# A change to a kernel

A Trainium2 kernel in raw Bass. Each change is traced through the code before it is run; then its result is given, and at the end why.

## The inputs

From the reference program:

~~~python
D_MODEL = 1024
BATCH = 1
SEQ = 512
DEPTH = 2
CHUNK = 64
D_FF = 2816
FFN_RES = 0.5
D_CONV = D_MODEL // 2
CONV_A_WIDTH = 31
N_HEADS_B = 8
HEAD_DIM = 64
D_ATTN = N_HEADS_B * HEAD_DIM
Q_BLOCK = 128
CONV_C_WIDTH = 3
D_SHORT = D_MODEL
N_EVEN = (DEPTH + 1) // 2
N_ODD = DEPTH // 2
D_IN_EVEN = 2 * D_CONV + 3 * D_ATTN + N_HEADS_B
D_IN_ODD = 3 * D_SHORT
EPS = 1e-6
kernel_name = "hybrid_conformer_fox_shortconv_trunk"
_drawn_inputs = setup_inputs
def setup_inputs(seed: int = 0) -> dict:
    key = jax.random.key(seed)
    ks = iter(jax.random.split(key, 32))
    f32 = jnp.float32
    def nrm(shape, fan_in):
        return jax.random.normal(next(ks), shape, f32) * (fan_in ** -0.5)
    def gain(shape):
        return 1.0 + 0.02 * jax.random.normal(next(ks), shape, f32)
    return {
        "x": jax.random.normal(next(ks), (BATCH, SEQ, D_MODEL), f32),
        "ffn1_norm": gain((DEPTH, D_MODEL)),
        "ffn1_w_gate": nrm((DEPTH, D_MODEL, D_FF), D_MODEL),
        "ffn1_w_up": nrm((DEPTH, D_MODEL, D_FF), D_MODEL),
        "ffn1_w_down": nrm((DEPTH, D_FF, D_MODEL), D_FF),
        "mix_norm": gain((DEPTH, D_MODEL)),
        "ffn2_norm": gain((DEPTH, D_MODEL)),
        "ffn2_w_gate": nrm((DEPTH, D_MODEL, D_FF), D_MODEL),
        "ffn2_w_up": nrm((DEPTH, D_MODEL, D_FF), D_MODEL),
        "ffn2_w_down": nrm((DEPTH, D_FF, D_MODEL), D_FF),
        "ev_w_in": nrm((N_EVEN, D_MODEL, D_IN_EVEN), D_MODEL),
        "ev_b_f": jax.random.uniform(next(ks), (N_EVEN, N_HEADS_B), f32, 1.0, 5.0),
        "ev_conv_w": nrm((N_EVEN, CONV_A_WIDTH, D_CONV), CONV_A_WIDTH),
        "ev_conv_b": 0.01 * jax.random.normal(next(ks), (N_EVEN, D_CONV), f32),
        "ev_conv_norm": gain((N_EVEN, D_CONV)),
        "ev_q_norm": gain((N_EVEN, HEAD_DIM)),
        "ev_k_norm": gain((N_EVEN, HEAD_DIM)),
        "ev_w_out": nrm((N_EVEN, D_CONV + D_ATTN, D_MODEL), D_CONV + D_ATTN),
        "od_w_in": nrm((N_ODD, D_MODEL, D_IN_ODD), D_MODEL),
        "od_conv_w": nrm((N_ODD, CONV_C_WIDTH, D_SHORT), CONV_C_WIDTH),
        "od_w_out": nrm((N_ODD, D_SHORT, D_MODEL), D_SHORT),
    }
def setup_inputs(seed=0):
    import zlib
    import numpy as np
    out = dict(_drawn_inputs(seed))
    spreads = {}
    factors = {'ffn1_norm': 3.495,
     'ffn2_norm': 4.824,
     'ev_conv_b': 5.274,
     'ev_conv_norm': 4.657,
     'ev_q_norm': 8.0,
     'ev_k_norm': 8.0}
    for name, (base, spread) in spreads.items():
        noise = np.random.default_rng([zlib.crc32(name.encode()), seed]).standard_normal(out[name].shape)
        drawn = base * np.exp(spread * noise) if base else spread * noise
        out[name] = __import__('jax').numpy.asarray(drawn.astype(out[name].dtype))
    for name, factor in factors.items():
        out[name] = (out[name] * factor).astype(out[name].dtype)
    return out
~~~

## The kernel

This version passes the check below. Parts that the changes do not touch are left out, as marked.

~~~python
import math
from contextlib import ExitStack
import concourse.bass as bass
from concourse import mybir
P = 128
BANKS = 8
EPS = 1e-6
MASKED = -1.0e30
class Phase:
    def __init__(self, kind, units, row_tiles, **more):
        self.kind, self.units, self.row_tiles = kind, units, row_tiles
        self.groups = units // 4
        self.norm = more.get("norm")
        self.next_norm = more.get("next_norm")
        self.gate = more.get("gate")
        self.source = more.get("source")
        self.weights = more.get("weights")
        self.factor = more.get("factor", 1.0)
        self.next = None
def plan(phases):
    unit = pair = gate_act = h = 0
    for n, ph in enumerate(phases):
        ph.unit0, ph.pair0, ph.act0, ph.h0, ph.pair_end = unit, pair, gate_act, h, pair
# ... lines 24 to 33 left out
def trunk(nc, t_in, out):
    f32, f32r = mybir.dt.float32, mybir.dt.float32r
    ACT, ALU, AX = mybir.ActivationFunctionType, mybir.AluOpType, mybir.AxisListType
    x_in = t_in["x"]
    _, S, D = x_in.shape
    FF = t_in["ffn1_w_gate"].shape[2]
    CONV = t_in["ev_conv_w"].shape[2]
    TAPS = t_in["ev_conv_w"].shape[1]
    TAPS_C = t_in["od_conv_w"].shape[1]
    HEADS = t_in["ev_b_f"].shape[1]
    HD = t_in["ev_q_norm"].shape[1]
    ATT = HEADS * HD
    KD, KF, TB = D // P, FF // P, S // P
    CB, AB = CONV // P, ATT // P
    HALF = KF // 2
    QK = 2 * AB
    w = {k: v[0] if v.shape[0] == 1 else v for k, v in t_in.items() if k.startswith(("ev_w", "od_w"))}
    def swiglu(name, layer, norm, next_norm):
        return [
            Phase("pair", 2 * KF, KD, norm=norm, gate="silu",
                  weights=(t_in[name + "_w_gate"][layer], 0, t_in[name + "_w_up"][layer], 0)),
            Phase("resid", 2 * KD, HALF, next_norm=next_norm, source="h", factor=0.5,
                  weights=t_in[name + "_w_down"][layer]),
        ]
# ... lines 58 to 71 left out
    A_GATE, VP, A_OUT = phases[2], phases[4], phases[5]
    LAST = phases[-1]
    base = -(-nc.sbuf_base // 64) * 64
    end = [base]
    def room(nbytes):
        at = end[0]
        end[0] += -(-nbytes // 32) * 32
        return at
    def at(name, shape, dt, offset):
        return nc.alloc_sbuf_tensor_at(name, shape, dt, offset=offset)
    def own(name, shape, dt=f32):
        return at(name, shape, dt, room(4 * math.prod(shape[1:])))
    ROW = 4 * S
    SLOT = P * HALF
    x = own("x", [P, KD, S])
    XG = room(2 * KD * ROW)
    xg_hi, xg_lo = at("xg_hi", [P, KD, S], f32r, XG), at("xg_lo", [P, KD, S], f32r, XG + KD * ROW)
    H = room(2 * KF * ROW)
# ... lines 90 to 93 left out
    GATE, ACTED, SCALED, HID = room(2 * ROW), room(2 * ROW), room(ROW), room(ROW)
    gate = at("gate", [P, 2, S], f32, GATE)
    acted = at("acted", [P, 2, S], f32, ACTED)
    scaled = at("scaled", [P, S], f32, SCALED)
# ... lines 98 to 101 left out
    WIDE = 2 * P
    ident, ones = own("ident", [P, P]), own("ones", [P, P])
    ident_r, mask_r = own("ident_r", [P, P], f32r), own("mask_r", [P, P + WIDE], f32r)
    GAINS = 6 * KD
    GAIN_COL = [(n % 3 * 2 + n // 3) * KD for n in range(6)]
    FIRST = 2 * KD
    V_CB, V_CN, V_OD = GAINS, GAINS + CB, GAINS + 2 * CB
    V_Q = V_OD + TAPS_C * KD
    NVEC = V_Q + 2
# ... lines 111 to 127 left out
    VAT = H + 4 * AB * ROW
    v_hi, v_lo = at("v_hi", [P, TB, ATT], f32r, VAT), at("v_lo", [P, TB, ATT], f32r, VAT + TB * ATT * 4)
    wf_hi, wf_lo = at("wf_hi", [P, KD, P], f32r, VAT), at("wf_lo", [P, KD, P], f32r, VAT + KD * P * 4)
    CAT = VAT + 2 * TB * ATT * 4
# ... lines 132 to 134 left out
    AIN = CAT + 2 * KD * ROW
    a_in = at("a_in", [P, CB, S], f32, AIN)
# ... lines 137 to 142 left out
    NORM_AT = H + (AB + 2) * ROW
# ... lines 144 to 148 left out
    head_fan = [at(f"head_fan{n}", [2 * HEADS, AB, P], f32, off) for n, off in enumerate((VAT + 2 * KD * P * 4, AIN))]
    qk_nrm = at("qk_nrm", [P, 2, S], f32, ACTED)
    lf = [at(f"lf{i}", [HEADS, S], f32, H + (AB + i) * ROW) for i in range(4)]
    NPROD = 4
# ... lines 153 to 157 left out
    HALF_ROWS = [TB, TB // 2]
    PT = [XG + 2 * sum(HALF_ROWS) * WIDE * 4 * par for par in range(2)]
# ... lines 160 to 163 left out
    NPR = 8
    PROBS_B = PT[1] + 2 * sum(HALF_ROWS) * WIDE * 4
# ... lines 166 to 174 left out
    DVE_TILES, ACT_TILES = [0, 2], [1, 3]
    TAPS_A, TAPS_QK = [0, 4, 3, 4, 4, 4, 4, 4], [2, 2, 4, 2, 4, 1, 4, 4]
    assert sum(TAPS_A) + sum(TAPS_QK[:2]) == TAPS
    TAPS_T = 1
    ACT_TAPS_A, ACT_TAPS_QK, ACT_TAPS_V, ACT_TAPS_T = [3, 3, 4, 3], [2, 3, 4, 4, 4, 4, 4, 4], [4, 4, 4], 2
    assert sum(ACT_TAPS_A) + sum(ACT_TAPS_QK) + sum(ACT_TAPS_V) + 4 * ACT_TAPS_T == TAPS * len(ACT_TILES)
    HEAD_ORDER = [half * AB + j for j in range(AB) for half in range(2)]
    CUM_AT = 6
    V_FANS = [(1, 2), (2, 1), (3, 1)]
    Q_ORDER = [TB - 1, TB - 2, 1, 0]
    TILES = HEADS * TB
    PAIRS = TILES // 2
    CHUNKS = PAIRS // 2
    INV_AT, TURN_AT, PT_AT, PV_AT, OUT_AT = 1, 2, 3, 5, 8
    STEPS = TB * (AB - 1) + OUT_AT + 2
    NEXT_SPLIT = (12, 14)
    def every(t, offset, period, count):
        n = (t - offset) // period
        return n if t >= offset and (t - offset) % period == 0 and n < count else None
    def tile_of(i):
        return 2 * (i // (2 * TB)) + i % 2, Q_ORDER[i // 2 % TB]
    def probs(i, n):
        return (probs_a, probs_b)[i // 4 % 2][:, i % 4, 0:n]
    A_SQ, A_SUM = [4, 6, 8, 14], PAIRS
    assert sorted(Q_ORDER) == list(range(TB))
    MERGE_AT = (STEPS - 4, STEPS - 3)
    SILU_AT = [(0, 2), (0, 3), (1, 0), (1, 1)]
    SRC = {"h": (h_hi, h_lo), "y": (y_hi, y_lo)}
    def raws(ap):
        return ap.bitcast(f32)
    with ExitStack() as ctx:
        bank = [ctx.enter_context(nc.psum_tensor(f"bank{i}", [P, S], f32)) for i in range(BANKS)]
        def sem(name):
            return ctx.enter_context(nc.semaphore(name))
# ... lines 209 to 223 left out
        gate_scaled, gate_acted, gate_ready, pair_out = (
            sem("gate_scaled"), sem("gate_acted"), sem("gate_ready"), sem("pair_out"))
        hhi_ready, hlo_ready = sem("hhi_ready"), sem("hlo_ready")
        step = sem("step")
        wf_cleared, wfhi_ready, wflo_ready, f_done = (
            sem("wf_cleared"), sem("wfhi_ready"), sem("wflo_ready"), sem("f_done"))
        col_done, col_ready = sem("col_done"), sem("col_ready")
        lf_abs, lf_exp, lf_log, cum_ready = (
            sem("lf_abs"), sem("lf_exp"), sem("lf_log"), sem("cum_ready"))
        cum_cleared, cumhi_ready, cumlo_ready = sem("cum_cleared"), sem("cumhi_ready"), sem("cumlo_ready")
        a_rstd, conv_moved, v_done = sem("a_rstd"), sem("conv_moved"), sem("v_done")
        inv_ready, probs_ready = sem("inv_ready"), sem("probs_ready")
        pt_cleared = sem("pt_cleared")
        fan_ready, rsel_ready, rsel_step = sem("fan_ready"), sem("rsel_ready"), sem("rsel_step")
        qk_out, qk_sq, qk_sum = sem("qk_out"), sem("qk_sq"), sem("qk_sum")
        qk_mean, qk_root, qk_rstd, qk_fanned = sem("qk_mean"), sem("qk_root"), sem("qk_rstd"), sem("qk_fanned")
        qk_scaled, qkhi_ready, qklo_ready = sem("qk_scaled"), sem("qkhi_ready"), sem("qklo_ready")
# ... lines 241 to 245 left out
        conv_done, a_sq, a_added, a_sum = sem("conv_done"), sem("a_sq"), sem("a_added"), sem("a_sum")
# ... lines 247 to 254 left out
        def out_unit(g, u):
            return g % 2 * 4 + u, CB if g < 2 else 0
        def unit_view(ph, tensor, slot):
            if ph.kind == "v":
                return tensor[:, slot, 0:2 * ATT].rearrange("p (k n) -> p k n", k=2)
            return tensor[:, slot, 0:ph.row_tiles * P].rearrange("p (k n) -> p k n", k=ph.row_tiles)
        @block.sync
        def _(sp):
            def load(ph, g, u):
# ... lines 264 to 285 left out
                else:
                    sp.wait_ge(wlo_ready, g * 4 + (ph.unit0 + u - 3))
                sp.dma_start(unit_view(ph, raw, u), src).then_inc(w_arrived[u], 16)
            def load_vectors():
                for n, name in enumerate(("mix_norm", "ffn2_norm")):
# ... lines 291 to 308 left out
            QD = D // len(x_arrived)
# ... lines 310 to 330 left out
        def _(pool):
# ... lines 332 to 335 left out
            pool.affine_select(out=ident[:, :], in_=ident[:, :], compare_op=ALU.not_equal, fill=1.0, base=0,
                               pattern=[[-1, P]], channel_multiplier=1).then_inc(consts_ready, 1)
            pool.memset(head_sel[:, :, :], 0.0).then_inc(sel_ready, 1)
            pool.wait_ge(sel_ready, 1)
# ... lines 340 to 346 left out
            pool.affine_select(out=mask_r[:, P:2 * P], in_=raws(mask_r[:, P:2 * P]), compare_op=ALU.is_ge,
                               fill=MASKED, base=0, pattern=[[-1, P]], channel_multiplier=1).then_inc(sel_ready, 1)
            def add_squares(norm):
                if norm:
                    pool.wait_ge(ssq_done, norm)
                    pool.memset(sq_sum[:, :], 0.0).then_inc(sq_cleared, 1)
                pool.wait_ge(sq_cleared, norm + 1)
                with pool.Fori(0, KD // 2) as g:
                    for half in range(2):
                        pool.wait_ge(sq_ready, g * 2 + (KD * norm + half + 1))
                        pool.tensor_tensor(sq_sum[:, :], sq_sum[:, :], sq[:, half, :], ALU.add)\
                            .then_inc(sq_added, 1)
                        pool.wait_ge(sq_added, g * 2 + (KD * norm + half + 1))
            pool_taps = [0]
            def add_taps(n):
                for m in range(pool_taps[0], min(pool_taps[0] + n, TAPS * len(ACT_TILES))):
                    b, shift = ACT_TILES[m // TAPS], m % TAPS
                    if shift == 0:
                        continue
                    p = m - m // TAPS - 1
                    pool.wait_ge(tap_made, m + 1)
                    if p:
                        pool.wait_ge(tap_added, p)
                    pool.tensor_tensor(conv[:, b, shift:S], conv[:, b, shift:S], tap_prod[:, p % NPROD, 0:S - shift],
                                       ALU.add).then_inc(tap_added, 1)
                pool_taps[0] += n
            def gates(ph):
                pool.wait_ge(rstd_ready, ph.norm + 1)
                n = ph.units // 2
                def one(f, par):
                    src = gate if ph.gate == "none" else acted
                    if ph.gate == "none":
                        pool.wait_ge(gate_scaled, f + (ph.pair0 + 1))
                    else:
                        pool.wait_ge(gate_acted, f + (ph.act0 + 1))
                    if not isinstance(f, int) or ph.pair0 + f > 0:
                        pool.wait_ge(pair_out, f + ph.pair0)
                    pool.tensor_tensor(scaled[:, :], src[:, par, :], rstd[:, :], ALU.mult).then_inc(gate_ready, 1)
                one(0, 0)
                one(1, 1)
                if ph is A_GATE:
                    for f in range(2, n):
                        one(f, f % 2)
                        add_taps(ACT_TAPS_A[2 * f - 4])
                        add_taps(ACT_TAPS_A[2 * f - 3])
                else:
                    with pool.Fori(1, n // 2) as g:
                        for par in range(2):
                            one(g * 2 + par, par)
            for ph in phases:
# ... lines 397 to 405 left out
                    with pool.Fori(0, KD) as f:
                        pool.wait_ge(conv3_done, f + 1)
                        tile = c_out[:, bass.ds(f, 1), :]
                        pool.tensor_tensor(tile, tile, rstd[:, :].unsqueeze(1), ALU.mult).then_inc(y_gated, 1)
                if ph is A_GATE:
                    pool.wait_ge(pair_out, ph.pair0 + CB)
                    for n in range(2):
                        pool.memset(head_fan[n][:, :, :], 0.0).then_inc(fan_ready, 1)
                    pool.wait_ge(fan_ready, 2)
                    for n in range(2):
                        for half in range(2):
                            view = head_fan[n][:, half::2, :].rearrange("r j (a c) -> r j a c", a=2)
                            pool.affine_select(out=view, in_=view, compare_op=ALU.not_equal, fill=1.0,
                                               base=-2 * (half * AB + n * AB // 2),
                                               pattern=[[-2, AB // 2], [-1, 2], [0, HD]], channel_multiplier=1)\
                                .then_inc(fan_ready, 1)
                    pool.wait_ge(fan_ready, 6)
                    pool.wait_ge(rstd_ready, 2)
                    pool.wait_ge(gate_acted, ph.act0 + CB)
                    pool.memset(raws(row_sel[:, :, :]), 0.0).then_inc(rsel_step, 1)
                    for n, off in enumerate(range(0, P, 32)):
                        pool.wait_ge(rsel_step, n + 1)
                        done = rsel_ready if off == P - 32 else rsel_step
                        pool.affine_select(out=row_sel[:, :, :], in_=raws(row_sel[:, :, :]), compare_op=ALU.not_equal,
                                           fill=1.0, base=-off, pattern=[[-1, HEADS], [0, P]],
                                           channel_multiplier=1).then_inc(done, 1)
                    for n in range(QK):
                        add_taps(ACT_TAPS_QK[n])
                        if n == CUM_AT - 1:
                            pool.memset(raws(cum_r[:, :]), 0.0).then_inc(cum_cleared, 1)
                            pool.memset(raws(ncum_r[:, :]), 0.0).then_inc(cum_cleared, 1)
                if ph is VP:
                    add_taps(sum(ACT_TAPS_V))
                    pool.wait_ge(unit_done, ph.unit0 + ph.units)
                    for par in range(2):
# ... lines 441 to 444 left out
                    for t in range(STEPS):
# ... lines 446 to 453 left out
                        if t in A_SQ[1:]:
# ... lines 455 to 459 left out
                            pool.tensor_tensor(sq_sum[:, :], first, sq[:, b % 2, :], ALU.add).then_inc(a_added, 1)
                    pool.wait_ge(a_rstd, 1)
                    for b in range(CB):
                        pool.tensor_tensor(conv[:, b, :], conv[:, b, :], rstd[:, :], ALU.mult).then_inc(a_scaled, 1)
# ... lines 464 to 468 left out
        def _(act):
            act.dma_start(first_rows[:, :], t_in["ffn1_norm"].rearrange("l (k p) -> (l k) p", p=P))\
                .then_inc(first_arrived, 16)
            def split_hi(ph, g, u):
# ... lines 473 to 482 left out
                else:
                    act.wait_ge(w_arrived[u % 4], g * 16 + 16 * (i // 4 + 1))
                    act.wait_ge(unit_done, g * 4 + (i - 1))
                act.activation(w_hi[:, u % 2, 0:n], raw[:, u % 4, 0:n], ACT.Copy).then_inc(whi_ready, 1)
            def new_x(j, half, norm):
                act.wait_ge(x_new, j + (KD * norm + 1))
                if not isinstance(j, int) or KD * norm + j >= 2:
                    act.wait_ge(sq_added, j + (KD * norm - 1))
                one = bass.ds(j, 1)
                act.activation(xg_hi[:, one, :], x[:, one, :], ACT.Copy, scale=vec[:, bass.ds(j + GAIN_COL[norm], 1)])\
                    .then_inc(xhi_ready, 1)
                act.activation(sq[:, half:half + 1, :], x[:, one, :], ACT.Square).then_inc(sq_ready, 1)
            def norm_root(ready, n, mean, out_root, done):
                act.wait_ge(ready, n)
                act.activation(out_root, mean, ACT.Sqrt).then_inc(done, 1)
            def pair(ph):
                def group(g):
                    first = isinstance(g, int) and g == 0
                    for u in range(4):
# ... lines 502 to 506 left out
                        if ph is A_GATE and first and u == 3:
                            act.wait_ge(wf_arrived, 32)
                            act.wait_ge(wf_cleared, 2)
                            act.activation(wf_hi[:, :, 0:HEADS], wf_raw[:, :, :], ACT.Copy).then_inc(wfhi_ready, 1)
                        if first and u == 0:
                            norm_root(mean_ready, ph.norm + 1, mean_sq[:, :], root[:, :], root_ready)
                            split_hi(ph, g, 3)
                        if u % 2 == 0 and ph.gate != "none":
                            func = ACT.Silu if ph.gate == "silu" else ACT.Sigmoid
                            act.wait_ge(gate_scaled, f + (ph.pair0 + 1))
                            if not first:
                                act.wait_ge(gate_ready, f + (ph.pair0 - 1))
# ... lines 519 to 525 left out
            def run_groups(ph, group):
                peeled = 2 if ph is LAST else 1
                for g in range(min(peeled, ph.groups)):
                    group(g)
                if ph.groups - 1 > peeled:
                    with act.Fori(peeled, ph.groups - 1) as g:
                        group(g)
                if ph.groups > peeled:
                    group(ph.groups - 1)
            def resid(ph):
                per_tile = 2 if ph.row_tiles == HALF else 1
                def group(g):
                    for u in range(4):
                        split_hi(ph, g, u + 2)
                        if u % per_tile == per_tile - 1 and ph.next_norm is not None:
                            j = g * (4 // per_tile) + u // per_tile
                            new_x(j, (u // per_tile) % 2, ph.next_norm)
                        if ph is LAST and u % 2 == 1:
                            send(g * 2 + u // 2 - 1, 1 - u // 2)
# ... lines 545 to 549 left out
            def merge(ph):
                for g in range(ph.groups):
                    for u in range(4):
                        split_hi(ph, g, u + 2)
                        if (g, u) in SILU_AT:
                            conv_silu(SILU_AT.index((g, u)))
                        if g >= 2:
                            tile = out_unit(g, u)[0]
                            new_x(tile, tile % 2, ph.next_norm)
# ... lines 559 to 573 left out
            def conv_taps(n):
                for m in range(act_taps[0], min(act_taps[0] + n, TAPS * len(ACT_TILES))):
                    b, shift = ACT_TILES[m // TAPS], m % TAPS
                    k = TAPS - 1 - shift
                    wk = conv_w[:, k * CB + b:k * CB + b + 1]
                    if shift == 0:
                        act.wait_ge(pair_out, A_GATE.pair0 + b + 1)
                        act.activation(conv[:, b, :], a_in[:, b, :], ACT.Identity, scale=wk,
                                       bias=vec[:, V_CB + b:V_CB + b + 1]).then_inc(tap_made, 1)
                        continue
                    p = m - m // TAPS - 1
                    if p >= NPROD:
                        act.wait_ge(tap_added, p - NPROD + 1)
                    act.activation(tap_prod[:, p % NPROD, 0:S - shift], a_in[:, b, 0:S - shift], ACT.Copy,
                                   scale=wk).then_inc(tap_made, 1)
                act_taps[0] += n
            def qk_high(n):
                t = HEAD_ORDER[n]
                dst = q_hi if t < AB else k_hi
                act.wait_ge(qk_scaled, n + 1)
                act.activation(dst[:, t % AB, :], qk_nrm[:, n % 2, :], ACT.Copy,
                               scale=qk_gain[:, t // AB:t // AB + 1]).then_inc(qkhi_ready, 1)
            def norm_squares(b, n):
                if n >= 2:
                    act.wait_ge(a_added, n - 1)
                act.activation(sq[:, n % 2, :], conv[:, b, :], ACT.Square).then_inc(a_sq, 1)
            def conv_silu(b):
                act.wait_ge(a_scaled, b + 1)
                act.activation(a_act[b][:, :], conv[:, b, :], ACT.Silu,
                               scale=vec[:, V_CN + b:V_CN + b + 1]).then_inc(a_acted, 1)
                act.wait_ge(a_acted, b + 1)
                act.activation(cat_hi[:, b, :], a_act[b][:, :], ACT.Copy).then_inc(ahi_ready, 1)
            def attention(ph):
                for t in range(STEPS):
# ... lines 608 to 616 left out
                    if 0 <= t - PT_AT < PAIRS:
                        for i in (2 * (t - PT_AT), 2 * (t - PT_AT) + 1):
# ... lines 619 to 623 left out
                            act.activation(pt_hi[par][chunk % 2][:, 0:qb + 1, c0:c0 + P],
                                           bank[4 + par][:, 0:(qb + 1) * P].rearrange("p (k q) -> p k q", q=P),
                                           ACT.Copy).then_inc(pthi_ready, 1)
                    if t < PAIRS:
                        for i in (2 * t, 2 * t + 1):
# ... lines 629 to 638 left out
                    if t in A_SQ:
                        n = A_SQ.index(t)
                        if n < 2:
                            act.wait_ge(conv_done, 1)
                            act.wait_ge(tap_added, (TAPS - 1) * n)
                        elif n == 2:
                            act.wait_ge(tap_added, (TAPS - 1) * 2)
                        else:
                            act.wait_ge(conv_done, 2)
                        norm_squares((0, 1, 3, 2)[n], n)
                    if t == A_SUM + 1:
                        norm_root(am_ready, 1, a_mean[:, :], a_root[:, :], ar_ready)
            act.wait_ge(consts_ready, 3)
            act.activation(ident_r[:, :], ident[:, :], ACT.Copy).then_inc(identr_ready, 1)
            act.wait_ge(first_ready, 1)
            new_x(0, 0, 0)
# ... lines 655 to 660 left out
            for ph in phases:
# ... lines 662 to 667 left out
                elif ph.kind == "single":
                    for i in range(ph.units):
                        split_hi(ph, i // 4, i % 4 + 2)
                        act.wait_ge(y_out, i + 1)
                        act.activation(y_hi[:, i, :], hid[:, :], ACT.Copy).then_inc(yhi_ready, 1)
                elif ph.kind == "qk":
                    act.wait_ge(vec_ready, 2)
                    act.activation(qk_gain[:, 0:1], vec[:, V_Q:V_Q + 1], ACT.Copy, scale=1.0 / math.sqrt(HD))\
                        .then_inc(qgain_ready, 1)
                    act.activation(qk_gain[:, 1:2], vec[:, V_Q + 1:V_Q + 2], ACT.Copy).then_inc(qgain_ready, 1)
                    for i in range(ph.units):
                        if i == AB + 1:
                            norm_root(qk_mean, 1, h_mean[:, :], h_root[:, :], qk_root)
                        split_hi(ph, i // 4, i % 4 + 2)
                        act.wait_ge(qk_out, i + 1)
                        if i >= 4:
                            act.wait_ge(qk_sum, i - 3)
                        act.activation(qk_sq_at[i % 4], qk_raw[:, i, :], ACT.Square).then_inc(qk_sq, 1)
                        if i == 1:
                            act.wait_ge(conv_done, 1)
                            act.activation(bank[7][:, :], a_in[:, DVE_TILES[1], :], ACT.Copy).then_inc(conv_moved, 1)
                        if i == 1:
                            act.wait_ge(lf_abs, 1)
                            act.activation(lf[2][:, :], lf[1][:, :], ACT.Exp, scale=-1.0).then_inc(lf_exp, 1)
                            act.wait_ge(lf_exp, 1)
                            act.activation(lf[3][:, :], lf[2][:, :], ACT.Ln, bias=1.0).then_inc(lf_log, 1)
                        if i == CUM_AT:
                            act.wait_ge(cum_ready, 1)
                            act.wait_ge(cum_cleared, 2)
                            for r in range(0, P, HD):
                                act.activation(cum_r[r:r + HEADS, :], cum[:, :], ACT.Copy).then_inc(cumhi_ready, 1)
                                act.activation(ncum_r[r:r + HEADS, :], cum[:, :], ACT.Copy, scale=-1.0)\
                                    .then_inc(cumhi_ready, 1)
                        conv_taps(ACT_TAPS_QK[i])
                elif ph.kind == "v":
# ... lines 703 to 713 left out
                    qk_high(4)
                    act.wait_ge(col_ready, 1)
                    for tb in range(TB):
                        if tb < TB - 1:
                            act.wait_ge(v_done, tb + 1)
                        else:
                            act.wait_ge(unit_done, ph.unit0 + ph.units)
# ... lines 721 to 724 left out
        def _(dve):
            links = [0]
            def link(instruction):
                links[0] += 1
                instruction.then_inc(step, 1)
                dve.wait_ge(step, links[0])
            def run_groups(ph, group):
                group(0)
                if ph.groups > 2:
                    with dve.Fori(1, ph.groups - 1) as g:
                        group(g)
                if ph.groups > 1:
                    group(ph.groups - 1)
            def split_lo(ph, g, u):
                if u >= 4 and isinstance(g, int) and g == ph.groups - 1:
                    ph, g, u = ph.next, 0, u - 4
                    if ph is None:
                        return
                n = ph.row_tiles * P
                dve.wait_ge(whi_ready, g * 4 + (ph.unit0 + u + 1))
                dve.tensor_tensor(w_lo[:, u % 2, 0:n], raw[:, u % 4, 0:n], raws(w_hi[:, u % 2, 0:n]), ALU.subtract)\
                    .then_inc(wlo_ready, 1)
            def xg_low(j, norm):
                dve.wait_ge(xhi_ready, j + (KD * norm + 1))
                one = bass.ds(j, 1)
                dve.scalar_tensor_tensor(xg_lo[:, one, :], x[:, one, :], vec[:, bass.ds(j + GAIN_COL[norm], 1)],
                                         raws(xg_hi[:, one, :]), ALU.mult, ALU.subtract).then_inc(xlo_ready, 1)
            def invert(mean, rough_, corr_, out_):
                link(dve.tensor_tensor(corr_, rough_, rough_, ALU.mult))
                link(dve.scalar_tensor_tensor(corr_, corr_, -0.5, mean, ALU.mult, ALU.mult))
                return dve.scalar_tensor_tensor(out_, corr_, 1.5, rough_, ALU.add, ALU.mult)
            tap_order = [(b, n) for b in DVE_TILES for n in range(TAPS)]
            taps, tap_step = [0], {}
            def conv_taps(n, late=False):
                for b, shift in tap_order[taps[0]:taps[0] + n]:
                    k = TAPS - 1 - shift
                    wk = conv_w[:, k * CB + b:k * CB + b + 1]
                    src = a_in[:, b, :] if late else bank[7][:, :]
                    if shift == 0:
                        if b == DVE_TILES[0]:
                            dve.wait_ge(pair_out, A_GATE.pair0 + b + 1)
                        else:
                            dve.wait_ge(conv_moved, 1)
                        op = dve.tensor_scalar(conv[:, b, :], src, wk, vec[:, V_CB + b:V_CB + b + 1],
                                               ALU.mult, ALU.add)
                    else:
                        dve.wait_ge(step, tap_step[b])
                        op = dve.scalar_tensor_tensor(conv[:, b, shift:S], src[:, 0:S - shift], wk,
                                                      conv[:, b, shift:S], ALU.mult, ALU.add)
                    if k == 0:
                        op.then_inc(conv_done, 1)
                    else:
                        links[0] += 1
                        op.then_inc(step, 1)
                        tap_step[b] = links[0]
                taps[0] += n
            def pair(ph):
                def group(g):
                    first = isinstance(g, int) and g == 0
                    for u in range(4):
# ... lines 785 to 807 left out
                        if u % 2 == 0:
# ... lines 809 to 812 left out
                            continue
                        dve.wait_ge(gate_ready, f + (ph.pair0 + 1))
                        if ph.gate == "silu":
                            dve.tensor_tensor(hid[:, :], bank[u][:, :], scaled[:, :], ALU.mult).then_inc(pair_out, 1)
                            dve.wait_ge(hhi_ready, f + (ph.h0 + 1))
                            one = bass.ds(f, 1)
                            dve.tensor_tensor(h_lo[:, one, :], hid[:, :].unsqueeze(1), raws(h_hi[:, one, :]),
                                              ALU.subtract).then_inc(hlo_ready, 1)
                        elif ph.gate == "sigmoid":
                            dst = bank[7][:, :] if f == DVE_TILES[0] else a_in[:, f, :]
                            dve.tensor_tensor(dst, bank[u][:, :], scaled[:, :], ALU.mult).then_inc(pair_out, 1)
                            conv_taps(TAPS_A[4 * g + u])
                        else:
                            c1, o1 = c_in[:, bass.ds(f, 1), :], c_out[:, bass.ds(f, 1), :]
                            dve.tensor_tensor(c1, bank[u][:, :].unsqueeze(1), scaled[:, :].unsqueeze(1), ALU.mult)\
                                .then_inc(pair_out, 1)
                            dve.wait_ge(pair_out, f + (ph.pair0 + 1))
                            for s in range(TAPS_C):
                                wk = vec[:, bass.ds(f + (V_OD + (TAPS_C - 1 - s) * KD), 1)]
# ... lines 832 to 879 left out
            def qk_low(n):
                t = HEAD_ORDER[n]
                lo, hi = (q_lo, q_hi) if t < AB else (k_lo, k_hi)
                dve.wait_ge(qk_fanned, n + 1)
                fanned = bank[(4 if n < AB else 6) + n % 2]
                dve.tensor_tensor(qk_nrm[:, n % 2, :], qk_raw[:, n, :], fanned[:, :], ALU.mult)\
                    .then_inc(qk_scaled, 1)
                dve.wait_ge(qkhi_ready, n + 1)
                dve.scalar_tensor_tensor(lo[:, t % AB, :], qk_nrm[:, n % 2, :], qk_gain[:, t // AB:t // AB + 1],
                                         raws(hi[:, t % AB, :]), ALU.mult, ALU.subtract).then_inc(qklo_ready, 1)
            heads = slice(0, 2 * HEADS)
            def head_mean(n):
                dve.wait_ge(qk_sum, AB * n)
                dve.tensor_scalar(h_mean[:, :], bank[6][heads, :], 1.0 / HD, EPS, ALU.mult, ALU.add)\
                    .then_inc(qk_mean, 1)
            def head_rough(n):
                dve.wait_ge(qk_root, n)
                link(dve.reciprocal(h_rough[:, :], h_root[:, :]))
            def head_invert(n):
                invert(h_mean[:, :], h_rough[:, :], h_corr[:, :], head_rstd[n - 1][:, :]).then_inc(qk_rstd, 1)
            def conv_norm(t):
                if t == A_SUM + 1:
                    dve.wait_ge(a_sum, 1)
                    dve.tensor_scalar(a_mean[:, :], bank[3][:, :], 1.0 / CONV, EPS, ALU.mult, ALU.add)\
                        .then_inc(am_ready, 1)
                if t in (A_SUM + 2, A_SUM + 3):
                    dve.wait_ge(ar_ready, 1)
                    for half in range(2):
                        n = (t - A_SUM - 2) * 2 + half
                        part = slice(n * P, (n + 1) * P)
                        link(dve.reciprocal(a_rough[:, part], a_root[:, part]))
                if t == A_SUM + 4:
                    link(dve.tensor_tensor(a_corr[:, :], a_rough[:, :], a_rough[:, :], ALU.mult))
                    link(dve.scalar_tensor_tensor(a_corr[:, :], a_corr[:, :], -0.5, a_mean[:, :], ALU.mult, ALU.mult))
                    dve.scalar_tensor_tensor(rstd[:, :], a_corr[:, :], 1.5, a_rough[:, :], ALU.add, ALU.mult)\
                        .then_inc(a_rstd, 1)
            def attention(ph):
                head_mean(2)
# ... lines 918 to 923 left out
                qk_low(3)
                dve.wait_ge(cumhi_ready, 2 * (P // HD))
                for r in range(32, P, HD):
                    dve.tensor_tensor(cum_r[r:r + HEADS, :], cum[:, :], raws(cum_r[0:HEADS, :]), ALU.subtract)\
# ... lines 928 to 936 left out
                for t in range(STEPS):
# ... lines 938 to 947 left out
                    for par in range(2):
                        j = every(t, OUT_AT + par, TB, AB)
                        if j is not None:
                            p0 = par * HD
                            dve.wait_ge(ohi_ready, 2 * j + par + 1)
                            dve.tensor_tensor(cat_lo[p0:p0 + HD, CB + j, :], bank[6 + par][p0:p0 + HD, :],
                                              raws(cat_hi[p0:p0 + HD, CB + j, :]), ALU.subtract).then_inc(olo_ready, 1)
                    if 0 <= t - PT_AT < PAIRS:
                        for i in (2 * (t - PT_AT), 2 * (t - PT_AT) + 1):
                            qb, par, c = tile_of(i)[1], i % 2, i // 4 % 2
                            dve.wait_ge(pthi_ready, i + 1)
                            dst = (slice(None), slice(0, qb + 1), slice(qb % 2 * P, (qb % 2 + 1) * P))
                            dve.tensor_tensor(pt_lo[par][c][dst],
                                              bank[4 + par][:, 0:(qb + 1) * P].rearrange("p (k q) -> p k q", q=P),
                                              raws(pt_hi[par][c][dst]), ALU.subtract).then_inc(ptlo_ready, 1)
                    if QK - 3 + t < QK:
                        qk_low(QK - 3 + t)
                    conv_taps(TAPS_T, late=True)
                    conv_norm(t)
                    if t in NEXT_SPLIT:
                        split_lo(ph, 0, 4 + NEXT_SPLIT.index(t))
            dve.wait_ge(first_turned, 1)
            dve.tensor_copy(vec[:, 0:FIRST], bank[7][:, 0:FIRST]).then_inc(first_ready, 1)
            for j in range(KD + 1):
# ... lines 972 to 981 left out
            for ph in phases:
# ... lines 983 to 999 left out
                elif ph.kind == "qk":
                    dve.wait_ge(col_done, 1)
                    dve.tensor_copy(rstd_col[:, :].unsqueeze(2),
                                    bank[4][:, :].rearrange("p (t c) -> p t c", t=TB)[:, :, 0:1]).then_inc(col_ready, 1)
                    for i in range(ph.units):
                        if i == AB + 1:
# ... lines 1006 to 1029 left out
        def _(pe):
            def product(dst, a, b, start, stop):
                pe.matmul(dst, a[0], b[0], start=start, stop=False)
                pe.matmul(dst, a[0], b[1], start=False, stop=False)
                return pe.matmul(dst, a[1], b[0], start=False, stop=stop)
            def weights(ph, u):
                return [unit_view(ph, t, u % 2) for t in (w_hi, w_lo)]
            def run_groups(ph, group):
                peeled = 2 if ph is LAST else 1
                for g in range(min(peeled, ph.groups)):
                    group(g)
                if ph.groups > peeled:
                    with pe.Fori(peeled, ph.groups) as g:
                        group(g)
            def projection(ph, g, u, wait_x=False, before=None):
                if before is None:
                    pe.wait_ge(wlo_ready, g * 4 + (ph.unit0 + u + 1))
                wh, wl = weights(ph, u)
                for k in range(KD):
                    if before:
                        before(k)
                    if wait_x:
                        pe.wait_ge(xlo_ready, KD * ph.norm + k + 1)
                    last = product(bank[u][:, :], (wh[:, k, :], wl[:, k, :]), (xg_hi[:, k, :], xg_lo[:, k, :]),
                                   k == 0, k == KD - 1)
                last.then_inc(unit_done, 1)
# ... lines 1056 to 1082 left out
            def turn_x(j):
                if j >= 2:
                    pe.wait_ge(x_new, j - 1)
                if j % (KD // len(x_arrived)) == 0:
                    pe.wait_ge(x_arrived[j // (KD // len(x_arrived))], 16)
                for tb in range(TB):
                    last = pe.transpose(bank[4 + j % 2][:, tb * P:(tb + 1) * P], x_rows[:, tb, j * P:(j + 1) * P],
                                        ident[:, :])
                last.then_inc(x_turned, 1)
            def turn_in(k):
                for j in ((0, 1, 2) if k == 0 else (k + 2,)):
                    if j < KD:
                        turn_x(j)
                if k == 0:
                    pe.wait_ge(wlo_ready, 1)
# ... lines 1098 to 1126 left out
            X_LAST = KD * 6
            def turn_out(j, half):
                pe.wait_ge(x_new, j + (X_LAST + 1))
                if not isinstance(j, int) or j >= 2:
                    pe.wait_ge(out_staged, j - 1)
                for tb in range(TB):
                    last = pe.transpose(bank[6 + half][:, tb * P:(tb + 1) * P], fin[:, half, tb * P:(tb + 1) * P],
                                        ident[:, :])
                last.then_inc(out_turned, 1)
            def merge_part(ph, g, u, ks):
                wh, wl = weights(ph, u)
                tile, k0 = out_unit(g, u)
                for k in ks:
                    if g == 0 and u == 0:
                        pe.wait_ge(olo_ready, 2 * k + 2)
                    elif g == 2 and u == 0:
                        pe.wait_ge(alo_ready, k + 1)
                    last = product(bank[tile][:, :], (wh[:, k, :], wl[:, k, :]),
                                   (cat_hi[:, k0 + k, :], cat_lo[:, k0 + k, :]), g < 2 and k == 0, g >= 2 and k == CB - 1)
                if ks[-1] == CB - 1:
                    last.then_inc(unit_done, 1)
            def merge(ph):
                for g in range(ph.groups):
                    for u in range(4):
                        pe.wait_ge(wlo_ready, 4 * g + ph.unit0 + u + 1)
                        merge_part(ph, g, u, [CB - 1] if g == 0 and u < 2 else list(range(CB)))
            def attention():
                def scores(t):
# ... lines 1155 to 1176 left out
                    for h, rows, dst in both:
                        pe.matmul(dst[:, c0:c0 + WIDE], ident_r[:, :], mask_r[:, P - m0:P - m0 + WIDE],
                                  start=False, stop=True).then_inc(scores_done, 1)
                def turn(t):
                    if t == 0:
                        pe.wait_ge(qk_scaled, AB)
                    for i in (2 * t, 2 * t + 1):
                        pe.wait_ge(probs_ready, i + 1)
                        if i >= 2:
                            pe.wait_ge(ptlo_ready, i - 1)
                        n = tile_of(i)[1] + 1
                        for kb in range(n):
                            last = pe.transpose(bank[4 + i % 2][:, kb * P:(kb + 1) * P],
                                                probs(i, n * P)[:, kb * P:(kb + 1) * P], ident[:, :])
                        last.then_inc(probs_turned, 1)
# ... lines 1192 to 1206 left out
                for t in range(STEPS):
                    if t < PAIRS:
                        scores(t)
                    if t == A_SUM:
                        pe.wait_ge(exp_done, 2 * t)
                        pe.wait_ge(a_added, CB - 1)
                        pe.matmul(bank[3][:, :], ones[:, :], sq_sum[:, :], start=True, stop=True).then_inc(a_sum, 1)
                    if QK - 3 + t < QK:
                        fan(QK - 3 + t)
# ... lines 1216 to 1221 left out
                    if t in MERGE_AT:
                        n = MERGE_AT.index(t)
                        pe.wait_ge(wlo_ready, A_OUT.unit0 + n + 1)
                        merge_part(A_OUT, 0, n, list(range(CB - 1)))
            def fan(n):
                if n == 0:
                    pe.wait_ge(fan_ready, 6)
                    pe.wait_ge(col_ready, 1)
                if n % AB == 0:
                    pe.wait_ge(qk_rstd, n // AB + 1)
                if n >= 2:
                    pe.wait_ge(qk_scaled, n - 1)
                pe.matmul(bank[(4 if n < AB else 6) + n % 2][:, :], head_fan[n // AB][:, n % AB, :], head_rstd[n // AB][:, :],
                          start=True, stop=True).then_inc(qk_fanned, 1)
            def head_sum(n):
                pe.wait_ge(qk_sq, n + 1)
                if n == AB:
                    pe.wait_ge(qk_mean, 1)
                pe.matmul(bank[6][0:2 * HEADS, :], head_sel[:, HEAD_ORDER[n], :], qk_sq_at[n % 4],
                          start=n % AB == 0, stop=n % AB == AB - 1).then_inc(qk_sum, 1)
# ... lines 1242 to 1244 left out
            for ph in phases:
# ... lines 1246 to 1251 left out
                elif ph.kind == "single":
                    for i in range(ph.units):
                        if i >= 4:
                            pe.wait_ge(y_out, i - 3)
                        else:
                            pe.wait_ge((gate_scaled, pair_out)[i % 2], ph.pair_end - 1 + i // 2)
                        projection(ph, i // 4, i % 4)
                elif ph.kind == "qk":
# ... lines 1260 to 1265 left out
                    for i in range(ph.units):
                        if i >= 4:
                            pe.wait_ge(qk_out, i - 3)
                        else:
                            pe.wait_ge((gate_scaled, pair_out)[i % 2], A_GATE.pair0 + CB - 1 + i // 2)
                        projection(ph, i // 4, i % 4)
                        if i >= 2:
# ... lines 1273 to 1276 left out
                elif ph.kind == "v":
                    for u in range(ph.units):
                        pe.wait_ge(wlo_ready, ph.unit0 + u + 1)
                        wh, wl = weights(ph, u)
                        for tb in range(TB):
# ... lines 1282 to 1290 left out
                            elif u == ph.units - 1:
                                last.then_inc(v_done, 1)
                            if (u, tb) in ((0, 0), (0, 1)):
                                head_sum(QK - 2 + tb)
                            elif (u, tb) in V_FANS:
                                fan(2 + V_FANS.index((u, tb)))
                    pe.wait_ge(cumlo_ready, 2 * (P // HD))
                    pe.wait_ge(rsel_ready, 1)
                    attention()
_INS = ["x", "ffn1_norm", "ffn1_w_gate", "ffn1_w_up", "ffn1_w_down", "mix_norm", "ffn2_norm", "ffn2_w_gate",
        "ffn2_w_up", "ffn2_w_down", "ev_w_in", "ev_b_f", "ev_conv_w", "ev_conv_b", "ev_conv_norm", "ev_q_norm",
        "ev_k_norm", "ev_w_out", "od_w_in", "od_conv_w", "od_w_out"]
def kernel(**inputs):
# ... lines 1304 to 1308 left out
    for name in _INS:
        a = np.ascontiguousarray(inputs[name])
        arrays[f"in_{name}"] = a
        t_in[name] = nc.dram_tensor(f"in_{name}", a.shape, mybir.dt.from_np(a.dtype), kind="ExternalInput").ap()
    out = nc.dram_tensor("out", inputs["x"].shape, mybir.dt.float32, kind="ExternalOutput").ap()
# ... lines 1314 to 1316 left out
~~~

## The check

Each version is built for the chip and then run in the instruction-level simulator with its race detector on. The run must end, and the outputs must be finite and agree with the reference within bounds. A version can fail by a data race, a semaphore race, a deadlock, NaN or inf, wrong values, a read of memory that it has not written, or a refusal by the build. The simulator fills memory that was never written with NaN and refuses most reads of bytes that still belong to an earlier tile.

## Change 1, to the kernel above

~~~diff
--- before.py
+++ after.py
@@ -231,7 +231,7 @@
         lf_abs, lf_exp, lf_log, cum_ready = (
             sem("lf_abs"), sem("lf_exp"), sem("lf_log"), sem("cum_ready"))
         cum_cleared, cumhi_ready, cumlo_ready = sem("cum_cleared"), sem("cumhi_ready"), sem("cumlo_ready")
-        a_rstd, conv_moved, v_done = sem("a_rstd"), sem("conv_moved"), sem("v_done")
+        a_rstd, v_done = sem("a_rstd"), sem("v_done")
         inv_ready, probs_ready = sem("inv_ready"), sem("probs_ready")
         pt_cleared = sem("pt_cleared")
         fan_ready, rsel_ready, rsel_step = sem("fan_ready"), sem("rsel_ready"), sem("rsel_step")
@@ -684,9 +684,6 @@
                             act.wait_ge(qk_sum, i - 3)
                         act.activation(qk_sq_at[i % 4], qk_raw[:, i, :], ACT.Square).then_inc(qk_sq, 1)
                         if i == 1:
-                            act.wait_ge(conv_done, 1)
-                            act.activation(bank[7][:, :], a_in[:, DVE_TILES[1], :], ACT.Copy).then_inc(conv_moved, 1)
-                        if i == 1:
                             act.wait_ge(lf_abs, 1)
                             act.activation(lf[2][:, :], lf[1][:, :], ACT.Exp, scale=-1.0).then_inc(lf_exp, 1)
                             act.wait_ge(lf_exp, 1)
@@ -755,16 +752,13 @@
                 return dve.scalar_tensor_tensor(out_, corr_, 1.5, rough_, ALU.add, ALU.mult)
             tap_order = [(b, n) for b in DVE_TILES for n in range(TAPS)]
             taps, tap_step = [0], {}
-            def conv_taps(n, late=False):
+            def conv_taps(n):
                 for b, shift in tap_order[taps[0]:taps[0] + n]:
                     k = TAPS - 1 - shift
                     wk = conv_w[:, k * CB + b:k * CB + b + 1]
-                    src = a_in[:, b, :] if late else bank[7][:, :]
+                    src = a_in[:, b, :]
                     if shift == 0:
-                        if b == DVE_TILES[0]:
-                            dve.wait_ge(pair_out, A_GATE.pair0 + b + 1)
-                        else:
-                            dve.wait_ge(conv_moved, 1)
+                        dve.wait_ge(pair_out, A_GATE.pair0 + b + 1)
                         op = dve.tensor_scalar(conv[:, b, :], src, wk, vec[:, V_CB + b:V_CB + b + 1],
                                                ALU.mult, ALU.add)
                     else:
@@ -819,8 +813,7 @@
                             dve.tensor_tensor(h_lo[:, one, :], hid[:, :].unsqueeze(1), raws(h_hi[:, one, :]),
                                               ALU.subtract).then_inc(hlo_ready, 1)
                         elif ph.gate == "sigmoid":
-                            dst = bank[7][:, :] if f == DVE_TILES[0] else a_in[:, f, :]
-                            dve.tensor_tensor(dst, bank[u][:, :], scaled[:, :], ALU.mult).then_inc(pair_out, 1)
+                            dve.tensor_tensor(a_in[:, f, :], bank[u][:, :], scaled[:, :], ALU.mult).then_inc(pair_out, 1)
                             conv_taps(TAPS_A[4 * g + u])
                         else:
                             c1, o1 = c_in[:, bass.ds(f, 1), :], c_out[:, bass.ds(f, 1), :]
@@ -962,7 +955,7 @@
                                               raws(pt_hi[par][c][dst]), ALU.subtract).then_inc(ptlo_ready, 1)
                     if QK - 3 + t < QK:
                         qk_low(QK - 3 + t)
-                    conv_taps(TAPS_T, late=True)
+                    conv_taps(TAPS_T)
                     conv_norm(t)
                     if t in NEXT_SPLIT:
                         split_lo(ph, 0, 4 + NEXT_SPLIT.index(t))
~~~

### Trace

1. The diff, hunk by hunk.
   - The semaphore `conv_moved` is no longer created.
   - In ACT's `qk` phase, at `i == 1`, the wait on `conv_done >= 1` and the copy of `a_in[:, 2, :]` into `bank[7]` are removed.
   - `conv_taps` on DVE loses `late`. Its source becomes `a_in[:, b, :]` for tiles 0 and 2, and its first-tap wait becomes `pair_out >= pair0 + b + 1` for both.
   - In the sigmoid branch of DVE's `pair`, tile f = 0 now goes to `a_in[:, 0, :]` instead of `bank[7]`. Tiles 1, 2 and 3 go to `a_in` as before.
   - The call in the attention loop drops `late=True`.

2. Does a use of the removed name remain? The printed uses of `conv_moved` were its creation, ACT's increment and DVE's wait, and all three go. No other printed line names it. Left-out lines cannot be checked for it.

3. Which waits left with the ACT block? Only `act.wait_ge(conv_done, 1)` went. The copy was the reason for it, since it overwrote `bank[7]` while tile 0's taps read it. ACT's later `norm_squares(0, 0)` at t = 4 has its own `act.wait_ge(conv_done, 1)`. Reads of `conv[:, 0, :]` therefore stay ordered after tile 0's last tap.

4. Are the new operands legal? `a_in` is f32 in SBUF, 128 partitions from partition 0, and so are `conv` and `conv_w`. `scalar_tensor_tensor` then has two SBUF tensor inputs with the same start quadrant. The Trainium skill's hang rule for VectorE needs inputs that start in different quadrants, so it does not apply. The tensor written at f = 0 has `bank[1]` as its one PSUM input, which is allowed.

5. Do the reads of tile 2 come after its write? The tap with shift 0 of b = 2 waits for `pair_out >= pair0 + 3`. The write of f = 2 raises `pair_out` to that value, on DVE itself, before that. Later taps wait on `tap_step[2]`, which is reached after shift 0. This part closes, and so does the late call, whose source was already `a_in`.

6. Do the reads of tile 0 come after its write? Shift 0 of b = 0 waits for `pair_out >= pair0 + 1`, which is the completion of the write of `a_in[:, 0, :]`. On the writer's side the order holds.

7. When are the taps of tile 0 read? The constants give `TAPS_A = [0, 4, 3, 4, 4, 4, 4, 4]`, which sums to 27, and `TAPS_QK[:2] = [2, 2]` adds 4, so 31 in all. The assert in the code states the same sum. The call printed after a gate, `conv_taps(TAPS_A[4 * g + u])`, at g = 1, u = 3 issues 4 taps after the write of f = 3. The remaining 4 fall in the first two units of `qk`; those call lines are left out, but the assert fixes their count. In any case at least the taps at g = 1, u = 3 are issued after `pair_out` has been raised for f = 3, so some reads of `a_in[:, 0, :]` follow that increment.

8. Who else owns the bytes of `a_in[:, 0, :]`? Before the change nobody wrote `a_in` tile 0, since f = 0 went to `bank[7]`, so the slot may have been lent out. The layout lines:
   - `a_in = at("a_in", [P, CB, S], f32, AIN)`, so tile 0 is bytes AIN to AIN + 512 · 4 = AIN + 2048 on all 128 partitions.
   - `head_fan = [at(f"head_fan{n}", [2 * HEADS, AB, P], f32, off) for n, off in enumerate((VAT + 2 * KD * P * 4, AIN))]`. For n = 1 the offset is AIN. The shape is [16, 4, 128], so 4 · 128 · 4 = 2048 bytes on partitions 0 to 15.
   
   `head_fan[1]` covers exactly `a_in[0:16, 0, :]`.

9. When does the pool write `head_fan[1]`? The lines are `pool.wait_ge(pair_out, ph.pair0 + CB)`, then `pool.memset(head_fan[n][:, :, :], 0.0).then_inc(fan_ready, 1)` for n = 0 and 1, then, after `fan_ready >= 2`, four `affine_select` calls, two of them on `head_fan[1]`. With CB = 4, the wait opens when f = 3's product completes, value pair0 + 4.

10. Is there an order between that memset and DVE's remaining reads? The pool's wait is met by the DVE instruction that writes `a_in[:, 3, :]`. The taps at g = 1, u = 3, four of them, are issued after it on DVE, each reading `src[:, 0:S - shift]` on all partitions, 0 to 15 included. Their completion is signalled on `step`, and the last tap's on `conv_done`. Between the `pair_out` wait and the memset the pool waits on neither. Before that point its tap waits are on `tap_made`, an ACT semaphore, and `tap_added`, its own. DVE for its part does not wait on `fan_ready` before those taps. Nothing orders a pool write of AIN to AIN + 2048 on partitions 0 to 15 against DVE reads of the same bytes.

11. Could the pool be held back by chance? In `A_GATE` its loop for f = 2 and 3 runs `one(f, f % 2)` and `add_taps` calls: 3 + 3 and then 4 + 3 entries. Those depend on ACT's taps, `tap_made` up to 13, and not on DVE's tile 0 taps. ACT's progress in turn depends on DVE through weight splits and `pair_out`, but ACT tiles 1 and 3 carry no wait on `conv_done` there any more, nor did any pool line. The Trainium skill states that engines run in parallel and are ordered only by semaphores, so a delay is no order.

12. What would the values be if the memset came early? The remaining taps of tile 0 would take zeros and the 0/1 pattern of `head_fan[1]` on channels 0 to 15 instead of the gated activations. On a chip the result would be finite but wrong. If the taps win, the values come out right. The pair of accesses stays unordered in both cases.

13. Remaining places, briefly. The attention call reads only `a_in[:, 2, :]`, at AIN + 4096, clear of `head_fan[1]`. ACT's tiles 1 and 3 are clear of it too. `bank[7]` has one user fewer, which adds no conflict. No wait that depended on `conv_moved` remains printed, so no hang appears.

14. Weighing. The move of tile 0 into `a_in[:, 0, :]` places it on the bytes of `head_fan[1]`, and the pool's only gate, `pair_out >= pair0 + CB`, opens before DVE's last taps on tile 0. A detector that follows semaphore order should report this memset against a DVE tap read whatever the timing, ahead of any comparison of outputs. Wrong values rank second, since they depend on the schedule. The forecast is a data race in SBUF.

Verdict before the run: it fails with a data race (chance of passing: 3 in 100).

### Result

The version failed with a data race.

~~~text
RaceCondition: Single-core race (core 0)
WRITE(head_fan1_115) without proper synchronization with prior op READ(a_in_99) which is DVE instruction #214, but this WRITE is only synchronized with DVE instructions through #213.
Prior Instruction I-3430 : DVE TensorScalarPtr wait:S[step]>=29 out=[dt.float32@conv_97_set+23:[[2048, 128], [1, 489]]] in=[dt.float32@a_in_99_set:[[2048, 128], [1, 489]], dt.float32@conv_w_70_set+28:[[124, 128], [1, 1]], dt.float32@conv_97_set+23:[[2048, 128], [1, 489]]] op0=AluOpType.mult reverse0=False op1=AluOpType.add reverse1=False apply_transpose=False is_tensor_scalar_addr=False is_scalar_tensor_tensor=True is_tensor_tensor_scan=False negate_second_output=False  update:S[step]++1
Current Instruction I-906 :  PL Memset out=[dt.float32@head_fan1_115_set:[[512, 16], [1, 512]]] mode=Const constant=0  update:S[fan_ready]++1
~~~

## Trying a fix

Step 10 found it: the memset of `head_fan1`, gated by `pair_out`, meets DVE read #214 of `a_in` tile 0, while the pool is synchronized only through #213. The pool must wait for tile 0's last tap, which `conv_done >= 1` signals.

~~~diff
--- before.py
+++ after.py
@@ -410,4 +410,5 @@
                 if ph is A_GATE:
                     pool.wait_ge(pair_out, ph.pair0 + CB)
+                    pool.wait_ge(conv_done, 1)
                     for n in range(2):
                         pool.memset(head_fan[n][:, :, :], 0.0).then_inc(fan_ready, 1)
~~~

`conv_done` first rises with tile 0's last tap, so every read of `a_in[:, 0, :]` precedes the memset. The risk is a deadlock: ACT's first taps in `qk` need at most `tap_added >= 10`, and the pool likely has 12 by then. ACT formerly waited for this same count at `i == 1`, so DVE needs nothing later from ACT. An unprinted overlay on tile 0 or a lost incidental order remains possible. Chance of passing: 84 in 100.

The patched version passed the check.

The run confirms the order from tile 0's last tap to the memset; it was not run on a chip. The patch cures the fault but adds more order than needed: `head_fan[0]`, `row_sel` and the pool's `add_taps` in `qk` wait too, though they do not touch the bytes of tile 0. Which of ACT's taps come first in `qk`, and so the forecast's `tap_added >= 10`, was a guess at left-out lines. The 12 needed no "likely": the pool's printed `add_taps` calls for f = 2 and 3 cover 3 + 3 + 4 + 3 = 13 taps, and the one with shift 0 is skipped, so 12 additions stand before the new wait.

## Why change 1 failed

The deciding rule is in the overview of the Trainium skill, "The Big Picture": engines run in parallel, and unsynchronised access to the same memory is a real hazard. Before the change tile 0 lay in `bank[7]`, so no printed line read the shared bytes through `a_in`, and the early memset met no tap. A chip could read zeros or fan ones there (not run).

The trace in hindsight. The trace's forecast was right. Steps 8 to 10 decided it: the shared 2048 bytes, the early `pair_out` gate, and no wait on DVE's later taps. The result settles step 11's doubt about delay: the checker found no order.

Step 11's "any more" is false: ACT's printed `conv_taps` had no such wait before either; the removed one stood in `qk` at `i == 1`. Step 13's "one user fewer" undercounts: `bank[7]` loses DVE's product write, DVE's tap reads and ACT's copy.

Step 7 placed the last four taps in `qk` from the assert, the call lines being left out. Step 12's wrong values share this cause and were not observed; the patched version orders the pair.

To carry over. When a value moves into an SBUF slot that its tensor had left unused, check every tensor that overlaps any of those bytes, and whether the gate of its first write covers the last read of the moved value, not just its production.
